# A change to a kernel

A Trainium2 kernel in Tile. Each change is traced through the code before it is run; then its result is given, and at the end why.

## The inputs

From the reference program:

~~~python
D_MODEL = 1024
BATCH = 1
SEQ = 256
DEPTH = 1
CHUNK = 64
Q_BLOCK = 128
N_MEM = 256
MIX_WIDTH = D_MODEL
FOX_WIDTH = MIX_WIDTH // 2
HGRN_WIDTH = MIX_WIDTH - FOX_WIDTH
FOX_HEAD_DIM = 64
FOX_HEADS = FOX_WIDTH // FOX_HEAD_DIM
HGRN_KEY_DIM = 128
HGRN_HEADS = HGRN_WIDTH // HGRN_KEY_DIM
HGRN_VAL_DIM = HGRN_WIDTH // HGRN_HEADS
X_HEADS = 4
X_HEAD_DIM = D_MODEL // X_HEADS
D_FF = 4 * D_MODEL
EPS = 1e-6
SPLITS = (FOX_WIDTH, FOX_WIDTH, FOX_WIDTH, FOX_HEADS, HGRN_WIDTH, HGRN_WIDTH, HGRN_WIDTH, HGRN_WIDTH)
IN_COLS = sum(SPLITS)
MEM_TOKENS = 256
N_MEM_HEADS = 4
DH_MEM = 128
MEM_WIDTH = N_MEM_HEADS * DH_MEM
N_DIFF_HEADS = 8
DH_DIFF = 64
DIFF_Q_WIDTH = N_DIFF_HEADS * 2 * DH_DIFF
DIFF_V_WIDTH = N_DIFF_HEADS * 2 * DH_DIFF
POOL_WINDOWS = (2, 4, 8, 16)
POOL_GROUPS = len(POOL_WINDOWS)
POOL_GROUP_WIDTH = 128
POOL_WIDTH = POOL_GROUPS * POOL_GROUP_WIDTH
N_BRANCHES = 3
D_FF_2 = 2816
CONV_WIDTH = 3
NORM_EPS = 1e-6
_drawn_inputs = setup_inputs
def setup_inputs(seed=0):
    out = dict(first_inputs(seed))
    for name, value in second_inputs(seed + 1).items():
        if name != "x":
            out[name + "_2"] = value
    return out
def setup_inputs(seed=0):
    import zlib
    import numpy as np
    out = dict(_drawn_inputs(seed))
    spreads = {}
    factors = {'norm_mix_g': 2.892,
     'hgrn_lb_logits': 8.0,
     'hgrn_norm_g': 5.323,
     'norm_x_g': 8.0,
     'norm_mem_g': 8.0,
     'lambda_q1_2': 64.0,
     'lambda_k1_2': 3.225,
     'lambda_q2_2': 22.04,
     'norm_mem_2': 8.0,
     'conv_b_2': 3.411,
     'norm_ff_g': 8.0,
     'lambda_k2_2': 8.0,
     'subln_g_2': 8.0,
     'pool_scale_2': 8.0}
    for name, (base, spread) in spreads.items():
        noise = np.random.default_rng([zlib.crc32(name.encode()), seed]).standard_normal(out[name].shape)
        drawn = base * np.exp(spread * noise) if base else spread * noise
        out[name] = __import__('jax').numpy.asarray(drawn.astype(out[name].dtype))
    for name, factor in factors.items():
        out[name] = (out[name] * factor).astype(out[name].dtype)
    return out
~~~

## The kernel

This version passes the check below. Parts that the changes do not touch are left out, as marked.

~~~python
from contextlib import ExitStack
import numpy as np
import concourse.bass as bass
import concourse.tile as tile
from concourse import mybir
from concourse.masks import make_identity
from concourse._compat import with_exitstack
F32 = mybir.dt.float32
F32R = mybir.dt.float32r
BF16 = mybir.dt.bfloat16
U8 = mybir.dt.uint8
AF = mybir.ActivationFunctionType
ALU = mybir.AluOpType
AX = mybir.AxisListType
P = 128
T = 256
D = 1024
EPS = 1e-6
NEG = -1e30
LEVELS = (1, 2, 4, 8, 16, 32)
N_RAW = 3
N_SPLIT = 6
HALVES = (slice(0, 512), slice(512, D))
TILES = (slice(0, P), slice(P, 3 * P))
class Granule:
    def __init__(self, src, nk, ncol, by_col):
        self.src, self.nk, self.ncol, self.by_col = src, nk, ncol, by_col
        self.raw, self.parts = None, [None, None]
@with_exitstack
def two_blocks(ctx: ExitStack, tc: tile.TileContext, a: dict, out: bass.AP):
    nc = tc.nc
    ctx.enter_context(tc.manual_schedule(engines={mybir.EngineType.PE}))
    const = ctx.enter_context(tc.tile_pool(name="const", bufs=1))
    wraw = ctx.enter_context(tc.tile_pool(name="wraw", bufs=N_RAW))
    wspl = ctx.enter_context(tc.tile_pool(name="wspl", bufs=N_SPLIT))
    gpool = ctx.enter_context(tc.tile_pool(name="gpool", bufs=2))
    ppool = ctx.enter_context(tc.tile_pool(name="ppool", bufs=2))
    small = ctx.enter_context(tc.tile_pool(name="small", bufs=16))
    dram = ctx.enter_context(tc.tile_pool(name="dram", bufs=1, space=bass.MemoryType.DRAM))
    psum = ctx.enter_context(tc.tile_pool(name="psum", bufs=2, space=bass.MemoryType.PSUM))
    V, S, G, PE = nc.vector, nc.scalar, nc.gpsimd, nc.tensor
    uid = [0]
    def nm(base):
        uid[0] += 1
        return f"{base}_{uid[0]}"
    h = const.tile([P, 2, D], F32, name="h")
    xh = const.tile([P, 8, T], F32, name="xh")
    xl = const.tile([P, 8, T], F32, name="xl")
    mh = const.tile([P, 8, T], F32, name="mh")
    ml = const.tile([P, 8, T], F32, name="ml")
    eh = const.tile([P, 8, T], F32, name="eh")
    el = const.tile([P, 8, T], F32, name="el")
    R = [const.tile([P, 2048], F32, name=f"r{i}") for i in range(6)]
    XT, MT, ME = (xh, xl), (mh, ml), (eh, el)
    def mm_t():
        return psum.tile([P, 512], F32, tag="mm", name=nm("mm"))
    def tp_t():
        return psum.tile([P, 512], F32, tag="tp", name=nm("tp"))
    def s_t():
        return psum.tile([P, 512], F32, tag="s", name=nm("s"), bufs=4)
    def sm_t():
        return small.tile([P, 8], F32, tag="sm", name=nm("sm"))
    def p_t():
        return ppool.tile([P, 768], F32, tag="P", name=nm("P"))
    def pt_t():
        return ppool.tile([P, 768], F32, tag="PT", name=nm("PT"))
    def r32(ap):
        return ap.bitcast(F32R)
    def gain(name):
        g = gpool.tile([P, D], F32, tag="g", name=nm("g"))
        ap = a[name]
        row = ap if len(ap.shape) == 2 else ap.rearrange("(o d) -> o d", o=1)
        nc.sync.dma_start(g, row.to_broadcast([P, D]))
        return g
    stream = []
    prog = []
    later = []
    at_dma, at_split, n_used = [0], [0], [0]
    def feed():
        while at_dma[0] < len(stream) and at_split[0] >= 2 * (at_dma[0] - N_RAW + 1):
            g = stream[at_dma[0]]
            g.raw = wraw.tile([P, g.nk, g.ncol], F32, tag="w", name=nm("w"))
            src = g.src.rearrange("(k p) c -> p k c", p=P)
            nc.sync.dma_start(g.raw, src)
            at_dma[0] += 1
    def split_next(pieces=None, low=V):
        g, i = stream[at_split[0] // 2], at_split[0] % 2
        if g.by_col:
            c = g.ncol // 2
            src, shape = g.raw[:, :, i * c:(i + 1) * c], [P, g.nk, c]
        else:
            k = g.nk // 2
            src, shape = g.raw[:, i * k:(i + 1) * k, :], [P, k, g.ncol]
        hi = wspl.tile(shape, F32R, tag="wh", name=nm("wh"))
        lo = wspl.tile(shape, F32R, tag="wl", name=nm("wl"))
        g.parts[i] = (hi, lo)
        at_split[0] += 1
        if pieces is None:
            S.copy(hi, src)
            low.tensor_tensor(lo, src, hi.bitcast(F32), op=ALU.subtract)
        else:
            k = shape[1] // 2
            for p in (np.s_[:, 0:k, :], np.s_[:, k:, :]):
                def piece(p=p):
                    S.copy(hi[p], src[p])
                    V.tensor_tensor(lo[p], src[p], hi[p].bitcast(F32), op=ALU.subtract)
                pieces.append(piece)
        feed()
    def pump(lead=N_SPLIT - 1):
        if at_split[0] < 2 * len(stream) and at_split[0] < n_used[0] + lead:
            split_next()
    def part(g, i, low=V):
        while g.parts[i] is None:
            assert at_split[0] < n_used[0] + N_SPLIT
            split_next(low=low)
        return g.parts[i]
    def release():
        n_used[0] += 1
    def place(fn, gran=None, pieces=()):
        if gran is not None:
            stream.append(gran)
        prog.append((fn, list(pieces)))
    def run(units, at=None):
        at = at or {}
        for i, (fn, gran) in enumerate(units):
            place(fn, gran, at.get(i, ()))
    def do(*pieces):
        prog.append((None, list(pieces)))
    def emit():
        for fn, pieces in prog:
            evac = fn() if fn is not None else None
            todo = later[:]
            later.clear()
            for f in todo:
                f()
            if fn is not None:
                pump()
            if evac is not None:
                evac()
            for f in pieces:
                f()
    def then(*fns):
        def go():
            fns[0]()
            if fns[1:]:
                then(*fns[1:])
        later.append(go)
    def mm3(o, lh, ll, rh, rl, first, last, rl_last=False):
        PE.matmul(o, lh, rh, start=first, stop=False)
        if rl_last:
            PE.matmul(o, ll, rh, start=False, stop=False)
        PE.matmul(o, lh, rl, start=False, stop=last and rl_last)
        if not rl_last:
            PE.matmul(o, ll, rh, start=False, stop=last)
    def a_units(src, xt, evac, nk=8):
        g = Granule(src, nk, 2048 // nk, True)
        st = {}
        def block(o, b, w, c):
            for k in range(nk):
                mm3(o[:, b * T:(b + 1) * T], w[0][:, k, c], w[1][:, k, c],
                    r32(xt[0][:, k, :]), r32(xt[1][:, k, :]), k == 0, k == nk - 1)
        def unit(i):
            w = part(g, i)
            if nk == 8:
                if i == 0:
                    st["o"] = mm_t()
                block(st["o"], i, w, slice(0, P))
                release()
                return (lambda: evac(0, st["o"])) if i else None
            else:
                o = mm_t()
                for b in range(2):
                    block(o, b, w, slice(b * P, (b + 1) * P))
                release()
                return lambda: evac(i, o)
        return [(lambda: unit(0), g), (lambda: unit(1), None)]
    def b_part(w, xt, t, k0, o, first, last):
        tok = slice(t * P, (t + 1) * P)
        for k in range(2):
            mm3(o, r32(xt[0][:, k0 + k, tok]), r32(xt[1][:, k0 + k, tok]), w[0][:, k, :], w[1][:, k, :],
                first and k == 0, last and k == 1)
    def b_units(src, xt, evac):
        gs_ = [Granule(src[kq * 512:(kq + 1) * 512, :], 4, 512, False) for kq in range(2)]
        st = {}
        def unit(i):
            if i == 0:
                st["o"] = [mm_t(), mm_t()]
            w = part(gs_[i // 2], i % 2)
            for t in range(2):
                b_part(w, xt, t, 2 * i, st["o"][t], i == 0, i == 3)
            release()
            def ev():
                for t in range(2):
                    evac(t, st["o"][t])
            return ev if i == 3 else None
        return [(lambda i=i: unit(i), gs_[i // 2] if i % 2 == 0 else None) for i in range(4)]
    def cols(w, c0, g):
        return w[:, c0 + g * 256:c0 + (g + 1) * 256]
    def ev_to(dst, scale=None):
        def ev(i, o):
            if scale is None:
                V.tensor_copy(dst, o)
            else:
                S.mul(dst, o, scale)
        return ev
    def grid(w, c0, n, dst, scale=None, xt=XT):
        u = []
        for g in range(n):
            u += a_units(cols(w, c0, g), xt, ev_to(dst[:, g * 512:(g + 1) * 512], scale))
        return u
    def rows(w, c0, n, dst, xt=XT):
        u = []
        for i in range(n):
            u += b_units(w[:, c0 + i * 512:c0 + (i + 1) * 512], xt,
                         lambda t, o, i=i: (V.tensor_copy if t else S.copy)(dst[:, t, i * 512:(i + 1) * 512], o))
        return u
    half = const.tile([P, 1], F32, name="half")
    one = const.tile([P, 1], F32, name="one")
    def power(v, n):
        r = sm_t()
        G.tensor_tensor(r[:, :n], v[:, :n], half.to_broadcast([P, n]), op=ALU.pow)
        return r
    def square(src, acc, eng=S):
        junk = small.tile([P, 512], BF16, tag="junk", name=nm("junk"), bufs=2)
        if eng is S:
            S.activation(junk, src, AF.Square, scale=1.0 / 32, accum_out=acc)
        else:
            V.scalar_tensor_tensor(junk, src, 1.0 / 1024, src, op0=ALU.mult, op1=ALU.mult, accum_out=acc)
    def rstd_row(ss):
        v = sm_t()
        V.tensor_scalar(v[:, 0:1], ss[:, 0:1], ss[:, 1:2], EPS, op0=ALU.add, op1=ALU.add)
        return power(v, 1)
    def scale_row(dst, src, r, g):
        for n in range(2):
            V.scalar_tensor_tensor(dst[:, HALVES[n]], src[:, HALVES[n]], r[:, 0:1], g[:, HALVES[n]],
                                   op0=ALU.mult, op1=ALU.mult)
    def xn_half(t):
        return R[4][:, t * D:(t + 1) * D]
    def split_to(dst, sl, src, scale=None):
        hi, lo = dst
        if scale is None:
            S.copy(r32(hi[sl]), src)
            V.tensor_tensor(r32(lo[sl]), src, hi[sl], op=ALU.subtract)
        else:
            S.activation(r32(hi[sl]), src, AF.Copy, scale=scale)
            V.scalar_tensor_tensor(r32(lo[sl]), src, scale, hi[sl], op0=ALU.mult, op1=ALU.subtract)
    def turn_rows(xn, t, dst, tile=tp_t):
        for c in range(2):
            o = tile()
            for k in range(4):
                kk = 4 * c + k
                PE.transpose(o[:, k * P:(k + 1) * P], xn[:, kk * P:(kk + 1) * P], ident)
            split_to(dst, np.s_[:, 4 * c:4 * c + 4, t * P:(t + 1) * P],
                     o.rearrange("p (k t) -> p k t", k=4))
    def turn_causal(pm):
        o = tp_t()[:, 0:384]
        for i in range(3):
            PE.transpose(o[:, i * P:(i + 1) * P], pm[:, i * P:(i + 1) * P], ident)
        return o
# ... lines 260 to 279 left out
        def norm():
            V.reciprocal(rs[:, 0:2], sums[:, 0:2])
            for t in range(2):
                V.tensor_scalar(pm[:, t, :], pm[:, t, :], rs[:, t:t + 1], None, op0=ALU.mult)
        then(norm)
        return pm
    def turn_full(pm):
        o = tp_t()
        for m in range(2):
            for t in range(2):
                PE.transpose(o[:, m * T + t * P:m * T + (t + 1) * P], pm[:, t, m * P:(m + 1) * P], ident)
        pt = pt_t()[:, 0:512]
        S.copy(pt, o)
        return pt.rearrange("p (m t) -> p m t", m=2)
    class Heads:
        def __init__(self, score, turn, pv):
            self.f, self.p, self.t = (score, turn, pv), {}, {}
        def S(self, i):
            def go():
                self.p[i] = self.f[0](i)
            return go
        def T(self, i):
            def go():
                self.t[i] = self.f[1](self.p.pop(i))
            return go
        def V(self, i):
            def go():
                self.f[2](i, self.t.pop(i))
            return go
    class Tail:
        def __init__(self, t, o, g):
            self.t, self.o, self.g, self.ss = t, o, g, sm_t()
            self.h, self.x = h[:, t, :], xn_half(t)
        def half(self, n):
            hn = self.h[:, HALVES[n]]
            V.tensor_tensor(hn, self.o[n], hn, op=ALU.add)
            self.sum_times(hn, n)
        def sum_times(self, src, n):
            square(src, self.ss[:, n:n + 1])
            if n:
                self.r = rstd_row(self.ss)
            self.times(src, n, 0)
        def times(self, src, n, i):
            V.tensor_tensor(self.x[:, HALVES[n]], src, self.g[i][:, HALVES[n]], op=ALU.mult)
        def scale(self, dst, r):
            for n in range(2):
                V.tensor_scalar(dst[:, HALVES[n]], self.x[:, HALVES[n]], r[:, 0:1], None, op0=ALU.mult)
        def renorm(self):
            ss = sm_t()
            for n in range(2):
                square(self.h[:, HALVES[n]], ss[:, n:n + 1])
            r = rstd_row(ss)
            for n in range(2):
                self.times(self.h[:, HALVES[n]], n, 1)
            self.scale(self.x, r)
        def finish(self):
            self.scale(self.x, self.r)
        def turn(self):
            turn_rows(self.x, self.t, XT)
    class BlockEnd(Tail):
        def finish(self):
            self.scale(self.h, self.r)
            self.renorm()
    class PostNorm(Tail):
        def half(self, n):
            self.sum_times(self.o[n], n)
        def scale(self, dst, r):
            V.tensor_scalar(dst[:, HALVES[0]], self.x[:, HALVES[0]], r[:, 0:1], None, op0=ALU.mult)
            S.mul(dst[:, HALVES[1]], self.x[:, HALVES[1]], r[:, 0:1])
        def add(self, c):
            V.scalar_tensor_tensor(self.h[:, c], self.x[:, c], self.r[:, 0:1], self.h[:, c],
                                   op0=ALU.mult, op1=ALU.add)
        def finish(self):
            for n in range(2):
                self.add(HALVES[n])
            self.renorm()
# ... lines 356 to 366 left out
    def end_stage(tails, close, fill, lead=None):
        def first():
            for _ in range(2):
                pump(N_SPLIT)
            close(0)()
            tails()[0].finish()
        def second():
            close(1)()
            tails()[1].finish()
# ... lines 376 to 382 left out
    def out_stage(src, xt, tail, gains, fill=(), at=None, lead=None):
        at = at or {}
        held = (2, 3) if lead is not None else ()
# ... lines 386 to 404 left out
        def close(t):
            def go():
                for n, j in ([(0, j) for j in held] if t else []) + [(1, j) for j in range(4)]:
                    if held and (t, n, j) == (1, 1, 3):
                        st["tails"][0].turn()
                    b_part(part(gr[n, j // 2], j % 2), xt, t, 2 * j, st["o"][t][n], j == 0, j == 3)
                    if t == 1:
                        release()
                    if t == 1 and n == 0 and j == 3:
                        st["tails"][t].half(0)
                st["tails"][t].half(1)
            return go
        end_stage(lambda: st["tails"], close, fill, lead)
    def ffn(ng, up, w_down, tail, gains, fill=(), hold=2, ahead=2):
        st = {}
        ups = [up(i) for i in range(ng)]
        gr = [Granule(w_down[i * 256:(i + 1) * 256, :], 2, D, False) for i in range(ng)]
        def start():
            st["o"] = [[s_t(), s_t()] for _ in range(2)]
            st["g"] = gains()
            st["tails"] = [tail(t, st["o"][t], st["g"]) for t in range(2)]
        def down(i, k, t, n):
            w, y = part(gr[i], k), ups[i][1]
            tok = slice(t * P, (t + 1) * P)
            mm3(st["o"][t][n], r32(y[0][:, k, tok]), r32(y[1][:, k, tok]),
                w[0][:, 0, HALVES[n]], w[1][:, 0, HALVES[n]], i == 0 and k == 0, i == ng - 1 and k == 1)
        def unit(i, k):
            for t in range(2):
                for n in range(2):
                    down(i, k, t, n)
            release()
        for i in range(-ahead, ng):
            if i == 0:
                do(start)
            if i + ahead < ng:
                run(ups[i + ahead][0])
            if i < 0:
                continue
            if i < ng - hold:
                for k in range(2):
                    place(lambda i=i, k=k: unit(i, k), gr[i] if k == 0 else None)
            else:
                stream.append(gr[i])
        def close(t):
            def go():
                for n in range(2):
                    for i in range(ng - hold, ng):
                        for k in range(2):
                            down(i, k, t, n)
                            if t == 1 and n == 1:
                                release()
                    st["tails"][t].half(n)
            return go
        end_stage(lambda: st["tails"], close, fill)
    ident = const.tile([P, P], F32, name="ident")
    causal = const.tile([P, T], BF16, name="causal")
    dist = const.tile([P, T], F32, name="dist")
    lvl = const.tile([P, 512], U8, name="lvl")
    vt = const.tile([P, 190], F32, name="vt")
    lamv = const.tile([P, 4, 64], F32, name="lamv")
    lam = const.tile([P, 4], F32, name="lam")
    lbc = const.tile([P, 8], F32, name="lbc")
    fbias = const.tile([8, 1], F32, name="fbias")
    cnt = const.tile([P, 4, 16], F32, name="cnt")
    pw = const.tile([P, 4, P], F32, name="pw")
    negF = dram.tile([8, T], F32, name="negF")
    nlam = lam[:, 2:3]
    pool_scale = vt[:, 8:12]
    conv_b = vt[:, 12:56]
    conv_w = (vt[:, 102:146], vt[:, 146:190], vt[:, 56:100])
    hgrn_g = vt[:, 100:101]
    subln_g = vt[:, 101:102]
    w_in = a["w_in"][0]
    rt = const.tile([P, 2], F32, name="rt")
    rB = R[3][:, 1792:2048]
    rB2 = rB.unsqueeze(1).to_broadcast([P, 2, T])
    def start():
        xin = a["x"][0].rearrange("(t p) d -> p t d", p=P)
        grow = R[5][0:8, 0:P]
        nc.scalar.dma_start(grow, a["norm_mix_g"][0].rearrange("(k p) -> k p", p=P))
        w0 = stream[0]
        w0.raw = wraw.tile([P, w0.nk, w0.ncol], F32, tag="w", name=nm("w"))
        src = w0.src.rearrange("(k p) c -> p k c", p=P)
        nc.sync.dma_start(h[:, 0, :], xin[:, 0, :])
        for k in range(2):
            nc.sync.dma_start(w0.raw[:, k, :], src[:, k, :])
        nc.sync.dma_start(h[:, 1, :], xin[:, 1, :])
        nc.sync.dma_start(w0.raw[:, 2:4, :], src[:, 2:4, :])
        at_dma[0] = 1
        feed()
        V.memset(half, -0.5)
        V.memset(one, 1.0)
        make_identity(nc, ident)
        g = const.tile([P, 8], F32, name="g8")
        o = mm_t()[:, 0:P]
        for _ in range(8):
            PE.matmul(o, ident, ident, start=True, stop=True)
        go = mm_t()[:, 0:8]
        PE.transpose(go, grow, ident[0:8, 0:8])
        V.tensor_copy(g, go)
        pieces = []
        for _ in range(2):
            split_next(pieces)
        def turn(t):
            o = [s_t(), s_t()]
            for k in range(8):
                PE.transpose(o[k // 4][:, k % 4 * P:(k % 4 + 1) * P], h[:, t, k * P:(k + 1) * P], ident)
            for k in range(8):
                split_to(XT, np.s_[:, k, t * P:(t + 1) * P], o[k // 4][:, k % 4 * P:(k % 4 + 1) * P], g[:, k:k + 1])
                if k % 2 and len(pieces) > 2 * (1 - t):
                    pieces.pop(0)()
        for t in range(2):
            turn(t)
            fv_part(0, t)
        release()
        ss = [sm_t(), sm_t()]
        for t in range(2):
            for n in range(2):
                square(h[:, t, HALVES[n]], ss[t][:, n:n + 1], (S, V)[n])
            V.tensor_copy(rt[:, t:t + 1], rstd_row(ss[t])[:, 0:1])
        st1 = ppool.tile([P, 768], F32, tag="P", name="st1")
        st2 = ppool.tile([P, 768], F32, tag="P", name="st2")
        nc.sync.dma_start(st1[0:8, :P], a["hgrn_lb_logits"].rearrange("l (c p) -> (l c) p", p=P))
        nc.sync.dma_start(st1[8:12, :P], a["pool_scale_2"][0].rearrange("(c p) -> c p", p=P))
        nc.sync.dma_start(st1[12:56, :P], a["conv_b_2"][0].rearrange("(c p) -> c p", p=P))
        nc.sync.dma_start(st1[56:100, :P], a["conv_w_2"][0, 2].rearrange("(c p) -> c p", p=P))
        nc.sync.dma_start(st1[100:101, :P], a["hgrn_norm_g"])
        nc.sync.dma_start(st1[101:102, :P], a["subln_g_2"])
        nc.sync.dma_start(st2[0:88, :P], a["conv_w_2"][0, 0:2].rearrange("l (c p) -> (l c) p", p=P))
        lvlf = ppool.tile([P, 768], F32, tag="PT", name="lvlf")
        def vectors():
            pv = tp_t()
            PE.transpose(pv[:, 0:102], st1[0:102, :P], ident[0:102, 0:102])
            PE.transpose(pv[:, 102:190], st2[0:88, :P], ident[0:88, 0:88])
            V.tensor_copy(vt, pv[:, 0:190])
            lb, oml, lbt, lbm = sm_t(), sm_t(), sm_t(), sm_t()
            V.tensor_tensor(lbm[:, 0:4], vt[:, 0:4], vt[:, 4:8], op=ALU.max)
            V.tensor_tensor(lbt[:, 0:4], vt[:, 0:4], lbm[:, 0:4], op=ALU.subtract)
            V.tensor_tensor(lbt[:, 4:8], vt[:, 4:8], lbm[:, 0:4], op=ALU.subtract)
            S.activation(lb, lbt, AF.Exp)
            V.tensor_tensor(oml[:, 0:4], lb[:, 0:4], lb[:, 4:8], op=ALU.add)
# ... lines 546 to 548 left out
        def tables():
            V.tensor_copy(lvl, lvlf[:, 0:512])
            V.tensor_scalar(causal, dist, -1000.0, NEG, op0=ALU.is_lt, op1=ALU.mult)
            G.memset(attn, 0.0)
        def row_factors():
            ones, diag = R[4][:, 0:P], R[4][:, P:3 * P]
            G.memset(ones, 1.0)
            for t in range(2):
                V.tensor_scalar(diag[:, t * P:(t + 1) * P], ident, rt[:, t:t + 1], None, op0=ALU.mult)
            o = s_t()[:, 0:T]
            PE.matmul(o, ones, diag, start=True, stop=True)
            V.tensor_copy(rB, o)
        def load_tables():
            nc.sync.dma_start(lvlf[:, 0:512], a["c_lvl"])
            nc.sync.dma_start(fbias, a["fox_f_bias"].rearrange("o h -> h o"))
            nc.sync.dma_start(dist, a["c_dist"])
        def load_later():
            for i, n in enumerate(("lambda_q1_2", "lambda_q2_2", "lambda_k1_2", "lambda_k2_2")):
                nc.sync.dma_start(lamv[:, i, :], a[n].to_broadcast([P, 64]))
            nc.sync.dma_start(cnt, a["c_cnt"])
            nc.sync.dma_start(pw, a["pool_w_2"][0].rearrange("g c d -> c g d"))
        def difference():
            V.tensor_tensor(lamv[:, 0:2, :], lamv[:, 0:2, :], lamv[:, 2:4, :], op=ALU.mult)
            V.tensor_reduce(lam[:, 0:2], lamv[:, 0:2, :], axis=AX.X, op=ALU.add)
            S.activation(lam[:, 0:2], lam[:, 0:2], AF.Exp)
            V.tensor_tensor(nlam, lam[:, 1:2], lam[:, 0:1], op=ALU.subtract)
            V.tensor_scalar(nlam, nlam, -0.2, None, op0=ALU.add)
        start.vectors, start.tables, start.difference = vectors, tables, difference
        start.load_tables, start.load_later, start.row_factors = load_tables, load_later, row_factors
    def start_in_order():
        with tc.manual_schedule():
            start()
    stream.append(Granule(w_in[0:512, 1024:1544], 4, 520, False))
    do(start_in_order)
    f_, q_ = R[0][:, 0:1024], R[0][:, 1024:2048]
    k_, gs = R[1][:, 0:1024], R[1][:, 1024:2048]
    fq = R[2][:, 0:1024].rearrange("p (j t) -> p j t", j=4)
    fk = R[2][:, 1024:2048].rearrange("p (j t) -> p j t", j=4)
    fv = R[3][:, 0:1024].rearrange("p (t c) -> p t c", t=2)
    gi = R[3][:, 1024:2048].rearrange("p (t c) -> p t c", t=2)
    attn = R[4][:, 0:1024]
    def ev_gf(g):
        def ev(i, o):
            s = slice(g * 512, (g + 1) * 512)
            V.tensor_tensor(f_[:, s].rearrange("p (b t) -> p b t", b=2), o.rearrange("p (b t) -> p b t", b=2), rB2,
                            op=ALU.mult)
            S.activation(f_[:, s], f_[:, s], AF.Sigmoid)
            def rest():
                for b in range(2):
                    j = 2 * g + b
                    sj = slice(j * T, (j + 1) * T)
                    V.tensor_scalar(f_[:, sj], f_[:, sj], lbc[:, 4 + j:5 + j], lbc[:, j:j + 1],
                                    op0=ALU.mult, op1=ALU.add)
                G.tensor_scalar(k_[:, s], f_[:, s], -1.0, 1.0, op0=ALU.mult, op1=ALU.add)
            then(rest)
        return ev
    def ev_token(dst, scale=None, silu=False):
        def ev(i, o):
            d, o = (x.rearrange("p (b t) -> p b t", b=2) for x in (dst, o))
            if scale is None:
                V.tensor_tensor(d, o, rB2, op=ALU.mult)
            else:
                V.scalar_tensor_tensor(d, o, scale, rB2, op0=ALU.mult, op1=ALU.mult)
            if silu:
                S.activation(dst, dst, AF.Silu)
        return ev
# ... lines 615 to 621 left out
    def chunks():
        return [(c * 4 + j, slice(j * T + c * P, j * T + (c + 1) * P)) for c in range(2) for j in range(4)]
    def later_blocks(b):
        s = s_t()
        for i, x in chunks():
            q2 = q_[:, x].rearrange("p (n two h) -> p n two h", two=2, h=b)[:, :, 1, :]
            o = s[:, i * 64:(i + 1) * 64].rearrange("p (n h) -> p n h", h=b)
            if b == 64:
                PE.matmul(o[0:64, 0, :], k_[:, x.start:x.start + 64], q2[:, 0, :], start=True, stop=True)
            else:
                PE.matmul(o, k_[:, x], q2, start=True, stop=True)
        return s
    def decay(b):
        n = 512 // b
        f = "p (n two h) -> p n two h"
        tv = Tl[b].rearrange("p (n two) -> p n two", two=2)
        qr = q_.rearrange(f, two=2, h=b)[:, :, 1, :]
        kl = k_.rearrange(f, two=2, h=b)[:, :, 0, :]
        V.tensor_tensor(qr, qr, tv[:, :, 0:1].to_broadcast([P, n, b]), op=ALU.mult)
        V.tensor_tensor(kl, kl, tv[:, :, 1:2].to_broadcast([P, n, b]), op=ALU.mult)
        if b < 64:
            V.tensor_tensor(Tl[2 * b].unsqueeze(2), tv[:, :, 0:1], tv[:, :, 1:2], op=ALU.mult)
    def at_c(c):
        return attn[:, c * 512:(c + 1) * 512]
    def lev_diag():
        s = [s_t(), s_t()]
        for i, x in chunks():
            PE.matmul(s[i // 4][:, i % 4 * P:(i % 4 + 1) * P], k_[:, x], q_[:, x], start=True, stop=True)
        V.tensor_tensor(q_, q_, f_, op=ALU.mult)
        f = "p (g t) -> p g t"
        for c in range(2):
            V.copy_predicated(at_c(c).rearrange(f, g=4), lvl[:, 384:512].unsqueeze(1).to_broadcast([P, 4, P]),
                              s[c].rearrange(f, g=4))
# ... lines 655 to 666 left out
    def lev64():
        s = later_blocks(64)
        decay(64)
        V.tensor_copy(attn.rearrange("p (g t) -> p g t", g=8)[0:64, :, 64:P],
                      s[0:64, :].rearrange("p (g t) -> p g t", g=8))
    def lev128():
        s = s_t()
        for j in range(4):
            PE.matmul(s[:, j * P:(j + 1) * P], k_[:, j * T:j * T + P], q_[:, j * T + P:(j + 1) * T],
                      start=True, stop=True)
        S.copy(offd, s)
    levels = [lev_diag] + [lambda i=i: lev(i) for i in range(6)] + [lev64, lev128]
    def h_out(c):
        def go():
            o = s_t()
            for j in range(4):
                oj = o[:, j * P:(j + 1) * P]
                js = slice(j * P, (j + 1) * P)
                if c == 1:
                    PE.matmul(oj, offd[:, js], gi[:, 0, js], start=True, stop=False)
                PE.matmul(oj, at_c(c)[:, js], gi[:, c, js], start=(c == 0), stop=True)
            ss, v = sm_t(), sm_t()
            sq = pt_t()[:, 0:512]
            S.activation(sq, o, AF.Square)
            f = "p (j v) -> p j v"
            st = {}
            def sums():
                V.tensor_reduce(ss[:, 0:4], sq.rearrange(f, j=4), axis=AX.X, op=ALU.add)
                V.tensor_scalar(v[:, 0:4], ss[:, 0:4], 1.0 / P, EPS, op0=ALU.mult, op1=ALU.add)
                st["r"] = power(v, 4)
            def scale():
                V.tensor_tensor(at_c(c).rearrange(f, j=4), o.rearrange(f, j=4),
                                st["r"][:, 0:4].unsqueeze(2).to_broadcast([P, 4, P]), op=ALU.mult)
                G.tensor_tensor(at_c(c), at_c(c), gs[:, c * 512:(c + 1) * 512], op=ALU.mult)
            then(sums, scale)
        return go
    def h_turn(c):
        def go():
            o = tp_t()
            for j in range(4):
                PE.transpose(o[:, j * P:(j + 1) * P], at_c(c)[:, j * P:(j + 1) * P], ident)
            split_to(MT, np.s_[:, 4:8, c * P:(c + 1) * P], o.rearrange("p (k t) -> p k t", k=4), hgrn_g)
        return go
    ff = []
    fv_g = [stream[0], Granule(w_in[512:D, 1024:1544], 4, 520, False)]
    fv_o = []
    def fv_part(i, t):
        if len(fv_o) == t:
            fv_o.append((mm_t(), tp_t()))
        w = part(fv_g[i // 2], i % 2)
        tok = slice(t * P, (t + 1) * P)
        for k in range(2):
            for c in range(2):
                cs = slice(c * 260, (c + 1) * 260)
                mm3(fv_o[t][c][:, 0:260], r32(xh[:, 2 * i + k, tok]), r32(xl[:, 2 * i + k, tok]),
                    w[0][:, k, cs], w[1][:, k, cs], i == 0 and k == 0, i == 3 and k == 1, True)
    def fv_unit(i):
        for t in range(2):
            fv_part(i, t)
        release()
        def ev():
            for t in range(2):
                o, r = fv_o[t], rt[:, t:t + 1]
                ff.append(sm_t())
                for dst, src in ((fv[:, t, 0:260], o[0][:, 0:260]), (ff[t], o[1][:, 252:260]),
                                 (fv[:, t, 260:512], o[1][:, 0:252])):
                    if t:
                        V.tensor_scalar(dst, src, r, None, op0=ALU.mult)
                    else:
                        S.mul(dst, src, r)
        return ev if i == 3 else None
    fox_bias = [x.rearrange("p (e c) -> p e c", e=2) for x in
                (R[3][:, 1024:1792], R[0][:, 512:1280], R[0][:, 1280:2048], R[1][:, 0:768])]
    def forget():
        o = s_t()[0:8, 0:T]
        for t in range(2):
            PE.transpose(o[:, t * P:(t + 1) * P], ff[t], ident)
        z = p_t()[0:8, :].rearrange("p (i t) -> p i t", i=3)
        V.tensor_scalar(z[:, 0, :], o, fbias, None, op0=ALU.add)
# ... lines 746 to 750 left out
        def cum():
            V.tensor_tensor(z[:, 0, :], z[:, 1, :], z[:, 0, :], op=ALU.subtract)
            V.memset(z[:, 1, :], 0.0)
            V.tensor_tensor_scan(z[:, 2, :], z[:, 0, :], z[:, 1, :], 0.0, op0=ALU.add, op1=ALU.add)
        then(cum, lambda: nc.sync.dma_start(negF, z[:, 2, :]))
    def load_bias(*pairs):
        def go():
            for p in pairs:
                row = negF[2 * p:2 * p + 2, :].rearrange("(o e) t -> o e t", o=1)
                nc.sync.dma_start(fox_bias[p][:, :, 0:P], row[:, :, 0:P].to_broadcast([P, 2, P]))
                nc.sync.dma_start(fox_bias[p][:, :, P:3 * P], row.to_broadcast([P, 2, T]))
            def mask():
                for p in pairs:
                    for e in range(2):
                        b = fox_bias[p][:, e, :].rearrange("p (n s) -> p n s", n=3)[:, 0:3:2, :]
                        G.tensor_tensor(b, b, causal[:, P:T].unsqueeze(1).to_broadcast([P, 2, P]), op=ALU.add)
            then(lambda: None, mask)
        return go
    def fox_scores(p):
        s = [s_t(), s_t()]
        for t in range(2):
            tile = TILES[t]
# ... lines 773 to 777 left out
        def norm():
            rs = sm_t()
            V.reciprocal(rs[:, 0:4], sums[:, 0:4])
            for e in range(2):
                for i in range(2):
                    eng = V if i else G
                    eng.tensor_scalar(pm[:, e, TILES[i]], pm[:, e, TILES[i]], rs[:, 2 * e + i:2 * e + i + 1], 1.0,
                                      op0=ALU.mult, op1=ALU.mult)
        then(norm)
        return pm
    def fox_turn(pm):
        pt = pt_t().rearrange("p (e c) -> p e c", e=2)
        for e in range(2):
            o = turn_causal(pm[:, e, :])
            if e:
                V.tensor_copy(pt[:, e, :], o)
            else:
                S.copy(pt[:, e, :], o)
        return pt
    def fox_pv(p, pt):
        o = tp_t()[:, 0:T]
        for e in range(2):
            hd = 2 * p + e
            oe = o[64 * e:64 * e + 64, :]
            vs = slice(hd * 64, hd * 64 + 64)
            PE.matmul(oe[:, 0:P], fv[:, 0, vs], pt[:, e, 0:P], start=True, stop=True)
            PE.matmul(oe[:, P:T], fv[:, 0, vs], pt[:, e, P:T], start=True, stop=False)
            PE.matmul(oe[:, P:T], fv[:, 1, vs], pt[:, e, T:3 * P], start=False, stop=True)
        split_to(MT, np.s_[:, p, :], o)
# ... lines 807 to 809 left out
        def load():
            src = a[name][0].rearrange("(t p) d -> p t d", p=P)
            st["g"] = gain(gname)
            for t in range(2):
                nc.sync.dma_start(xs[t], src[:, t, :])
        def sums(t):
            def go():
                ss = sm_t()
                for n in range(2):
                    square(xs[t][:, HALVES[n]], ss[:, n:n + 1])
                def mean():
                    st["r"] = rstd_row(ss)
                then(mean, lambda: scale_row(xs[t], xs[t], st["r"], st["g"]))
            return go
# ... lines 824 to 842 left out
    at = {
        2: [lambda: start.load_tables()], 3: [lambda: start.row_factors()], 4: [lambda: start.vectors()], 5: [forget],
        8: [load_bias(0)], 7: [lambda: start.tables()], 11: [lambda: start.load_later()],
        13: [levels[0], m_load], 14: [levels[1]], 15: [levels[2], lambda: start.difference()], 16: [levels[3], m_s0],
        17: [levels[4]], 18: [levels[5], m_s1], 19: [levels[6]], 20: [levels[7]], 21: [levels[8], fox.S(0)],
        22: [load_bias(1, 2, 3)], 23: [fox.T(0)], 24: [fox.S(1)], 25: [fox.V(0), m_t0],
# ... lines 849 to 855 left out
    def x_scores(hd):
        s = s_t().rearrange("p (t m) -> p t m", t=2)
        for t in range(2):
            for c in range(2):
                j = 2 * hd + c
                PE.matmul(s[:, t, :], xq[:, j, t * P:(t + 1) * P], xkT[:, j, :], start=(c == 0), stop=(c == 1))
        return full_softmax(s)
    def x_pv(hd, pt):
        o = tp_t()
        for c in range(2):
            cs = slice(hd * 256 + c * P, hd * 256 + (c + 1) * P)
            for m in range(2):
                PE.matmul(o[:, c * T:(c + 1) * T], xv[:, m, cs], pt[:, m, :], start=(m == 0), stop=(m == 1))
        split_to(MT, np.s_[:, 2 * hd:2 * hd + 2, :], o.rearrange("p (c t) -> p c t", c=2))
# ... lines 870 to 882 left out
    def y_tiles(i):
        f = "p (q k t) -> p q k t"
        v = R[i % 4][:, 0:1024].rearrange(f, q=2, k=2)
        y = MT[i // 2 % 2].rearrange("p k t -> p (k t)")[:, i % 2 * 1024:(i % 2 + 1) * 1024].rearrange(f, q=2, k=2)
        return v[:, 0], v[:, 1], y[:, 0], y[:, 1]
    w1 = a["w1"][0]
    def up1(i):
        ra, tt, yh, yl = y_tiles(i)
        def ev(_, o):
            S.activation(ra, o.rearrange("p (k t) -> p k t", k=2), AF.Relu)
            S.activation(r32(yh), ra, AF.Square)
            G.tensor_tensor(tt, ra, ra, op=ALU.mult)
            then(lambda: V.tensor_tensor(r32(yl), tt, yh, op=ALU.subtract))
        return a_units(cols(w1, 0, i), XT, ev), (yh, yl)
    ffn(16, up1, a["w2"][0], BlockEnd, lambda: [gain("final_norm_g"), gain("norm_mix_pre_2")], fill_mv)
    w2i = a["w_in_2"][0]
    QM, UP, GT = 3584, 3072, 4096
# ... lines 900 to 907 left out
    def gates(br):
        u_ = []
        for g in range(4):
            dst = gate[:, g * 512:(g + 1) * 512]
            def ev(i, o, dst=dst):
                S.activation(dst, o, AF.Sigmoid)
            u_ += a_units(cols(w2i, GT + br * D, g), XT, ev)
        return u_
    def m_scores(hd):
        s = s_t().rearrange("p (t m) -> p t m", t=2)
        for t in range(2):
            PE.matmul(s[:, t, :], qm[:, hd, t * P:(t + 1) * P], mk[:, hd, :], start=True, stop=True)
        return full_softmax(s)
    def m_pv(hd, pt):
        o = tp_t()[:, 0:T]
        for m in range(2):
            PE.matmul(o, mv[:, m, hd * P:(hd + 1) * P], pt[:, m, :], start=(m == 0), stop=(m == 1))
        split_to((oh, ol), np.s_[:, hd, :], o)
    def pool_window(g):
        def go():
            w = 2 << g
            tmp = [R[4][:, 1024:1280], R[4][:, 1280:1536]]
            src = u[:, g, :]
            n, i = 1, 0
            while n < w:
                dst = pl[:, g, :] if 2 * n == w else tmp[i % 2]
                G.tensor_copy(dst[:, 0:n], src[:, 0:n])
                G.tensor_tensor(dst[:, n:T], src[:, n:T], src[:, 0:T - n], op=ALU.add)
                src = dst
                i += 1
                n *= 2
            d = pl[:, g, :]
            G.tensor_tensor(d[:, 0:16], d[:, 0:16], cnt[:, g, :], op=ALU.mult)
            then(lambda: None, lambda: V.scalar_tensor_tensor(d, d, 1.0 / w, u[:, g, :],
                                                              op0=ALU.mult, op1=ALU.subtract))
        return go
    def pool_mix(g):
        def go():
            o = tp_t()[:, 0:T]
            PE.matmul(o, pw[:, g, :], pl[:, g, :], start=True, stop=True)
            split_to((ph, pl_), np.s_[:, g, :], o, pool_scale[:, g:g + 1])
        return go
    def ev_branch(c0, first, final=False):
        def ev(i, o):
            s = slice(c0 + i * 512, c0 + (i + 1) * 512)
            if first:
                V.tensor_tensor(mix[:, s], o, gate[:, s], op=ALU.mult)
                return
            V.tensor_tensor(gate[:, s], o, gate[:, s], op=ALU.mult)
            G.tensor_tensor(mix[:, s], mix[:, s], gate[:, s], op=ALU.add)
            if final:
                j = s.start // T
                then(lambda: split_to(XT, np.s_[:, j:j + 2, :], mix[:, s].rearrange("p (k t) -> p k t", k=2)))
        return ev
    def branch(w, xt, first):
        u_ = []
        for c in range(2):
            u_ += a_units(w[:, c * 512:(c + 1) * 512], xt, ev_branch(c * D, first), nk=4)
        return u_
# ... lines 967 to 978 left out
    def d_scores(hd):
        bias = small.tile([P, T], BF16, tag="bias", name=nm("bias"), bufs=2)
# ... lines 981 to 1001 left out
    def d_turn_p(pm):
        o = turn_causal(pm[:, 0, :])
        pt = pt_t()[:, 0:384]
        S.copy(pt, o)
        return pt
    def d_pv(hd, pt):
        o = tp_t()[:, 0:T]
        hs = slice(hd * P, (hd + 1) * P)
        PE.matmul(o[:, 0:P], pt[:, 0:P], vd[:, 0, hs], start=True, stop=True)
        PE.matmul(o[:, P:T], pt[:, P:T], vd[:, 0, hs], start=True, stop=False)
        PE.matmul(o[:, P:T], pt[:, T:3 * P], vd[:, 1, hs], start=False, stop=True)
        V.tensor_copy(ao[:, :, hs], o.rearrange("p (t v) -> p t v", t=2))
    def d_norm(q4):
        def go():
            hs = slice(q4 * 512, (q4 + 1) * 512)
            ss, v = sm_t(), sm_t()
            f = "p (j v) -> p j v"
            sq = [qd[:, q4 * D + t * 512:q4 * D + (t + 1) * 512] for t in range(2)]
            for t in range(2):
                S.activation(sq[t], ao[:, t, hs], AF.Square)
            st = {}
            def sums():
                for t in range(2):
                    V.tensor_reduce(ss[:, 4 * t:4 * t + 4], sq[t].rearrange(f, j=4), axis=AX.X, op=ALU.add)
                V.tensor_scalar(v, ss, 1.0 / P, EPS, op0=ALU.mult, op1=ALU.add)
                st["r"] = power(v, 8)
            def scale():
                r = st["r"]
                V.tensor_scalar(r, r, 0.8, None, op0=ALU.mult)
                for t in range(2):
                    av = ao[:, t, hs].rearrange(f, j=4)
                    V.tensor_tensor(av, av, r[:, 4 * t:4 * t + 4].unsqueeze(2).to_broadcast([P, 4, P]), op=ALU.mult)
            then(sums, scale)
        return go
    def d_turn(q4, t):
        def go():
            o = tp_t()
            for j in range(4):
                c = q4 * 512 + j * P
                PE.transpose(o[:, j * P:(j + 1) * P], ao[:, t, c:c + P], ident)
            split_to(MT, np.s_[:, 4 * q4:4 * q4 + 4, t * P:(t + 1) * P], o.rearrange("p (k t) -> p k t", k=4),
                     subln_g)
        return go
# ... lines 1045 to 1066 left out
    g_psum = [[None, None], [None, None]]
    def lead(t, turn):
        def unit():
            for c in range(2):
                g_psum[c][t] = s_t() if c else mm_t()
                n = 2 if c else 4
                for i in range(n):
                    if t == 0 and (c, i) == (1, 1):
                        turn()
                    b_part(part(g_lead[2 * c + i // 2], i % 2, G if (c, i) == (0, 3) else V), XT, t, 2 * i, g_psum[c][t],
                           i == 0, i == 3)
                    if t == 1:
                        release()
            return lambda: S.copy(g_rows[:, 0, t, :], g_psum[0][t])
        prog.append((unit, []))
        if t == 0:
            stream.extend(g_lead[0:3])
    def lead_rest(i):
        def unit():
            w = part(g_lead[3], i)
            for t in range(2):
                b_part(w, XT, t, 4 + 2 * i, g_psum[1][t], False, i == 1)
            release()
            def evac():
                for t in range(2):
                    S.copy(g_rows[:, 1, t, :], g_psum[1][t])
            return evac if i else None
        return unit
    out_stage(a["w_out_2"][0], XT, PostNorm, lambda: [gain("norm_mix_post_2"), gain("norm_ffn_pre_2")], lead=lead)
    def conv(o, y, j0):
        for b in range(2):
# ... lines 1098 to 1106 left out
    def up2(i):
        yg, yv, yh, yl = y_tiles(i)
        def ev_g(_, o):
            conv(o, yg, 2 * i)
            then(lambda: S.activation(yg, yg, AF.Gelu_apprx_tanh))
        def ev_v(_, o):
            conv(o, yv, 22 + 2 * i)
            G.tensor_tensor(yv, yg, yv, op=ALU.mult)
            def split():
                S.copy(r32(yh), yv)
                V.tensor_tensor(r32(yl), yv, yh, op=ALU.subtract)
            then(lambda: None, split)
        def turn_g():
            o = tp_t()
            for b in range(2):
                for t in range(2):
                    PE.transpose(o[:, b * T + t * P:b * T + (t + 1) * P],
                                 g_rows[:, i // 2, t, (i % 2 * 2 + b) * P:(i % 2 * 2 + b + 1) * P], ident)
            ev_g(0, o)
        units = a_units(cols(wu, F2, i), XT, ev_v)
        if i < 4:
            if i == 1:
                units = [(lead_rest(0), g_lead[3]), (lead_rest(1), None)] + units
            first = units[0][0]
            units[0] = (lambda: (first(), turn_g)[1], units[0][1])
            return units, (yh, yl)
        return a_units(cols(wu, 0, i), XT, ev_g) + units, (yh, yl)
    ffn(11, up2, a["w_down_2"][0], Last, lambda: [gain("norm_ffn_post_2")])
    emit()
def _constants():
    t = np.arange(P)[:, None]
    d = t + P - np.arange(T)[None, :]
    dist = np.where(d >= 0, -d, -1e38).astype(np.float32)
    lvl = np.zeros((P, 512), np.float32)
    for i, b in enumerate(LEVELS):
        pair = np.repeat(np.arange(64 // b), b)[None, :]
        lvl[:, 64 * i:64 * (i + 1)] = (t // b) == 2 * pair
    lvl[:, 384:512] = np.eye(P)
    cnt = np.zeros((P, 4, 16), np.float32)
    for g in range(4):
        w = 2 << g
        cnt[:, g, :] = w / np.minimum(np.arange(16) + 1, w)
    return {"c_dist": dist, "c_lvl": lvl, "c_cnt": cnt}
_INS = ['x', 'mem', 'norm_mix_g', 'w_in', 'fox_f_bias', 'hgrn_lb_logits', 'hgrn_norm_g', 'w_out',
# ... lines 1151 to 1155 left out
def kernel(**inputs):
    import numpy as _np
    import concourse.bacc as _bacc
    import concourse.tile as _tile
    from concourse import mybir as _mybir
    from concourse.bass_utils import run_bass_kernel_spmd as _run
    nc = _bacc.Bacc("TRN2", target_bir_lowering=False, num_devices=1)
    arrays, args = {}, {}
    values = {name: inputs[name] for name in _INS}
    values.update(_constants())
    for name, value in values.items():
        v = _np.ascontiguousarray(value)
        arrays[f"in_{name}_dram"] = v
        args[name] = nc.dram_tensor(
            f"in_{name}_dram", v.shape, _mybir.dt.from_np(v.dtype), kind="ExternalInput").ap()
    out = nc.dram_tensor("out_0_dram", (1, T, D), F32, kind="ExternalOutput").ap()
    with _tile.TileContext(nc) as tc:
        two_blocks(tc, args, out)
    r = _run(nc, [arrays], core_ids=[0])
    return r.results[0]["out_0_dram"]
~~~

## The check

Each version is built for the chip and then run in the instruction-level simulator with its race detector on. The run must end, and the outputs must be finite and agree with the reference within bounds. A version can fail by a data race, a semaphore race, a deadlock, NaN or inf, wrong values, a read of memory that it has not written, or a refusal by the build. The simulator fills memory that was never written with NaN and refuses most reads of bytes that still belong to an earlier tile. Tile gives a tile its slot at its first write; tiles of one tag take their slots in the order in which the code first writes them, while other ready work may be reordered; a deadlock over slots is found when the kernel is built.

## Change 1, to the kernel above

~~~diff
--- before.py
+++ after.py
@@ -1,4 +1,4 @@
-from contextlib import ExitStack
+from contextlib import ExitStack, contextmanager, nullcontext
 import numpy as np
 import concourse.bass as bass
 import concourse.tile as tile
@@ -103,7 +103,7 @@
             for p in (np.s_[:, 0:k, :], np.s_[:, k:, :]):
                 def piece(p=p):
                     S.copy(hi[p], src[p])
-                    V.tensor_tensor(lo[p], src[p], hi[p].bitcast(F32), op=ALU.subtract)
+                    low.tensor_tensor(lo[p], src[p], hi[p].bitcast(F32), op=ALU.subtract)
                 pieces.append(piece)
         feed()
     def pump(lead=N_SPLIT - 1):
@@ -126,19 +126,39 @@
             place(fn, gran, at.get(i, ()))
     def do(*pieces):
         prog.append((None, list(pieces)))
-    def emit():
-        for fn, pieces in prog:
-            evac = fn() if fn is not None else None
-            todo = later[:]
-            later.clear()
-            for f in todo:
-                f()
-            if fn is not None:
-                pump()
-            if evac is not None:
-                evac()
-            for f in pieces:
-                f()
+    ordered = (mybir.EngineType.Activation, mybir.EngineType.DVE, mybir.EngineType.Pool,
+               mybir.EngineType.SP)
+    @contextmanager
+    def in_order():
+        body = nc.cur_bb.bb.instructions
+        n = len(body)
+        yield
+        body = nc.cur_bb.bb.instructions
+        last = {}
+        for i, ins in enumerate(body):
+            if ins.engine not in ordered:
+                continue
+            if i >= n and ins.engine in last:
+                tc.add_manual_dep(ins, last[ins.engine].name,
+                                  mybir.DependencyInfo(mybir.DependencyClass.NoSync, mybir.DependencyReason.DATA),
+                                  reason="in_order")
+            last[ins.engine] = ins
+    def emit(first=0):
+        for i, (fn, pieces) in enumerate(prog):
+            with (in_order() if i < first else nullcontext()):
+                evac = fn() if fn is not None else None
+                todo = later[:]
+                later.clear()
+                for f in todo:
+                    f()
+                if fn is not None and i >= first:
+                    pump()
+                if evac is not None:
+                    evac()
+                if fn is not None and i < first:
+                    pump()
+                for f in pieces:
+                    f()
     def then(*fns):
         def go():
             fns[0]()
@@ -478,7 +498,18 @@
     rt = const.tile([P, 2], F32, name="rt")
     rB = R[3][:, 1792:2048]
     rB2 = rB.unsqueeze(1).to_broadcast([P, 2, T])
+    def turned(t, k):
+        return start.xo[k % 4][:, (2 * t + k // 4) * P:(2 * t + k // 4 + 1) * P]
+    def split_x(i, t):
+        for k in (2 * i, 2 * i + 1):
+            split_to(XT, np.s_[:, k, t * P:(t + 1) * P], turned(t, k), start.g[:, k:k + 1])
+    def factor(t):
+        ss = sm_t()
+        for n in range(2):
+            square(h[:, t, HALVES[n]], ss[:, n:n + 1], (S, V)[n])
+        V.tensor_copy(rt[:, t:t + 1], rstd_row(ss)[:, 0:1])
     def start():
+        start.xo = [s_t() for _ in range(4)]
         xin = a["x"][0].rearrange("(t p) d -> p t d", p=P)
         grow = R[5][0:8, 0:P]
         nc.scalar.dma_start(grow, a["norm_mix_g"][0].rearrange("(k p) -> k p", p=P))
@@ -493,6 +524,7 @@
         at_dma[0] = 1
         feed()
         V.memset(half, -0.5)
+        S.copy(rt[:, 0:1], half)
         V.memset(one, 1.0)
         make_identity(nc, ident)
         g = const.tile([P, 8], F32, name="g8")
@@ -502,26 +534,23 @@
         go = mm_t()[:, 0:8]
         PE.transpose(go, grow, ident[0:8, 0:8])
         V.tensor_copy(g, go)
+        start.g = g
         pieces = []
-        for _ in range(2):
-            split_next(pieces)
-        def turn(t):
-            o = [s_t(), s_t()]
+        for low in (V, G):
+            split_next(pieces, low)
+        for t in range(2):
             for k in range(8):
-                PE.transpose(o[k // 4][:, k % 4 * P:(k % 4 + 1) * P], h[:, t, k * P:(k + 1) * P], ident)
-            for k in range(8):
-                split_to(XT, np.s_[:, k, t * P:(t + 1) * P], o[k // 4][:, k % 4 * P:(k % 4 + 1) * P], g[:, k:k + 1])
-                if k % 2 and len(pieces) > 2 * (1 - t):
-                    pieces.pop(0)()
-        for t in range(2):
-            turn(t)
+                PE.transpose(turned(t, k), h[:, t, k * P:(k + 1) * P], ident)
+            split_x(0, t)
+            if t == 0:
+                for piece in pieces[0:2]:
+                    piece()
             fv_part(0, t)
         release()
-        ss = [sm_t(), sm_t()]
-        for t in range(2):
-            for n in range(2):
-                square(h[:, t, HALVES[n]], ss[t][:, n:n + 1], (S, V)[n])
-            V.tensor_copy(rt[:, t:t + 1], rstd_row(ss[t])[:, 0:1])
+        split_x(1, 0)
+        pieces[2]()
+        split_x(1, 1)
+        pieces[3]()
         st1 = ppool.tile([P, 768], F32, tag="P", name="st1")
         st2 = ppool.tile([P, 768], F32, tag="P", name="st2")
         nc.sync.dma_start(st1[0:8, :P], a["hgrn_lb_logits"].rearrange("l (c p) -> (l c) p", p=P))
@@ -575,11 +604,8 @@
             V.tensor_scalar(nlam, nlam, -0.2, None, op0=ALU.add)
         start.vectors, start.tables, start.difference = vectors, tables, difference
         start.load_tables, start.load_later, start.row_factors = load_tables, load_later, row_factors
-    def start_in_order():
-        with tc.manual_schedule():
-            start()
     stream.append(Granule(w_in[0:512, 1024:1544], 4, 520, False))
-    do(start_in_order)
+    do(start)
     f_, q_ = R[0][:, 0:1024], R[0][:, 1024:2048]
     k_, gs = R[1][:, 0:1024], R[1][:, 1024:2048]
     fq = R[2][:, 0:1024].rearrange("p (j t) -> p j t", j=4)
@@ -724,6 +750,10 @@
         for t in range(2):
             fv_part(i, t)
         release()
+        if i < 3:
+            for t in range(2):
+                split_x(i + 1, t)
+            factor(i - 1)
         def ev():
             for t in range(2):
                 o, r = fv_o[t], rt[:, t:t + 1]
@@ -1132,7 +1162,7 @@
             return units, (yh, yl)
         return a_units(cols(wu, 0, i), XT, ev_g) + units, (yh, yl)
     ffn(11, up2, a["w_down_2"][0], Last, lambda: [gain("norm_ffn_post_2")])
-    emit()
+    emit(9)
 def _constants():
     t = np.arange(P)[:, None]
     d = t + P - np.arange(T)[None, :]
~~~

### Trace

1. Hunks, in order.
   - Imports gain `contextmanager` and `nullcontext`.
   - `piece` in `split_next` uses `low` in place of `V`; this touches tags `wh`/`wl`.
   - `in_order` adds same-engine NoSync edges on ACT, DVE, Pool and SP. `emit(first)` wraps the first entries in it and, for those, moves `pump()` after the evacuation.
   - `turned`, `split_x` and `factor` are new: PSUM tag `s` (four banks), `XT`, `rt`, and tags `sm` and `junk`.
   - `start` creates `start.xo`, adds `S.copy(rt[:, 0:1], half)` and `start.g`, gives the second split `low=G`, and interleaves transposes, splits and `fv_part`.
   - `start_in_order` goes, so `do(start)` runs under the outer PE-only manual schedule.
   - `fv_unit` adds `split_x(i + 1, t)` and `factor(i - 1)` for i < 3.
   - `emit(9)` is the call.

2. Do the new transposes collide in the four banks? `start.xo[k % 4][:, (2 * t + k // 4) * P:...]`: for t=0, k=0..3 take column block 0 of banks 0..3 and k=4..7 take block 1. For t=1 they take blocks 2 and 3. The 16 blocks are distinct and end at column 512. Transposes start and finish on their own and nothing accumulates in these banks, so cleared written-bits cost nothing; the Trainium skill's PSUM page says `first_mm` clears bits and not data. Earlier blocks survive.

3. Are the same banks touched by two engines at once? For t=1, PE writes banks 0 and 1 while `split_x(0, 0)` may be reading them, through ACT `S.activation` and DVE `scalar_tensor_tensor`. The skill says such overlap is an error by bank and quadrant. All accesses go through one tile per bank, and the generated dependencies serialise same-bank pairs of different engines. No hand-made semaphore is involved.

4. Does a later `s_t()` reclaim a bank while `xo` is still to be read? Tag `s` has four slots, all taken by `xo`, each held until its own tile's last read. The last read is `split_x(3, t)` in `fv_unit(2)`. The next printed users are `row_factors` under key 3 and `forget` under key 5. The list that places the `fv_unit`s is left out. However, `fv_o` holds both `mm` and both `tp` slots until the `evac` of `fv_unit(3)`, so units using `mm` cannot sensibly stand between. `load_tables` at key 2 takes no PSUM. The printed lines give no conflict.

5. Is each `XT` slice written before its matmul? `fv_part(i, t)` reads k = 2i and 2i+1.
   - i=0: `split_x(0, t)` immediately precedes `fv_part(0, t)` in `start`.
   - i=1: `split_x(1, 0)` and `split_x(1, 1)` are at the end of `start`.
   - i=2: written inside `fv_unit(1)`.
   - i=3: k=6,7 written inside `fv_unit(2)`.

   Sixteen slices are written in all, each once, with the gain column `start.g[:, k:k + 1]` copied from `go` beforehand.

6. Are weight pieces made before use? Granule 0 has shape [P, 4, 520]; each half is [P, 2, 520] and each piece one k row. `pieces[0:2]` fill part 0 between `split_x(0, 0)` and `fv_part(0, 0)`. `pieces[2]` and `pieces[3]` fill part 1 before `fv_unit(1)`. The GpSimd subtraction reads `src` and `hi` in SBUF and writes `lo` in SBUF, so PSUM is not involved. The closure takes `low` from its own `split_next` call, so V and G stay separate.

7. `feed()` runs inside the second `split_next`, with at_split = 2 and at_dma = 3, so 2 >= 2*(3-2) holds. The load of granule 3 is emitted, needing the slot of granule 0 before the four pieces that read granule 0 are emitted. Can the SP order now close a cycle? The SP instructions chained after that load are the `st1`/`st2` loads and later ones. The pieces need granule 0's own loads, both ahead on SP. The splits between them on ACT and DVE need `h[:, 0, :]`, `h[:, 1, :]` and `grow`: the `h` loads are ahead on SP and `grow` is on the ACT queue. No piece waits on an SP instruction behind granule 3. The slot's release depends on all accessors, so the load waits rather than overwriting.

8. Do ordered entries 1 to 8 wait on something later in code? `pump` requires at_split < n_used + 5. After `start`, at_split = 2 and n_used = 1; after `fv_unit(1)`, n_used = 2 and split 2 is made; after `fv_unit(2)`, split 3. At at_split = 4, `feed` loads granule 4 into granule 1's slot, whose splits 2 and 3 are already emitted. A split s takes the slot of s-6, used by PE earlier, because s-6 < n_used-1. Moving `pump` after the evacuation changes only emission order, and the following unit still finds its part. A chain that follows code order with backward waits has no cycle here.

9. Is the edge direction right? `tc.add_manual_dep(ins, last[ins.engine].name, ...)` has the later instruction as source and the earlier as target, the same sense as an edge "to" an earlier instruction. It is NoSync, so it supplies order but no completion. Does anything lose completion by it? DVE read-after-write is not protected by DRAIN, by the skill's VectorE page, so the data edges must stay. Nothing in the change removes them; the manual edge is an addition. How an existing synchronising edge to the same predecessor is merged with it is builder behaviour that the printed lines do not show, and remains a residual risk.

10. `rt`: `S.copy(rt[:, 0:1], half)` reads `half` after `V.memset(half, -0.5)`, and the later `V.tensor_copy` overwrites it, a tracked WAW. `factor(0)` is in `fv_unit(1)` and `factor(1)` in `fv_unit(2)`. The printed readers, `rt[:, t:t + 1]` in the `ev` of `fv_unit(3)` and the diagonals in `row_factors`, come after. The placeholder -0.5 never reaches an output.

11. `factor` takes three `sm` tiles of 16 per call and two `junk` tiles of two. `factor(1)` reuses the two `junk` slots after `factor(0)`'s single writes. `h` is loaded and unmodified at that stage. The squares and row scales keep their old formulas, so values agree.

12. `mm`: the warm-up tile and `go` are finished by `V.tensor_copy(g, go)`; then `fv_o` takes both slots. PE order is t=0 transposes, `fv_part(0,0)`, t=1 transposes, `fv_part(0,1)`. The accumulating groups lie in `mm` and `tp` banks, never in `xo`.

13. Weighing: no fault follows from the printed lines. The riskiest new access is the late read of `xo` by `split_x(3, t)`, closed by the next `s_t()` being `row_factors` at key 3, after `factor` and the last split. The early load of granule 3 is closed by the release depending on all four pieces. What remains is how the builder treats the added edges. The forecast is that the version passes.

Verdict before the run: it passes the check (chance of passing: 77 in 100).

### Result

The version passed the check.

## Why change 1 passed

A near version deadlocked:

~~~text
DeadlockException: Deadlock detected!
Tile w_10_143 (needed by I-144, InstDMACopy from kernel.py::84) is waiting for a slot of tag 'w' of pool 'wraw' (bufs=3); all of that tag's slots are held by w_1_109, w_2_115, w_3_117.
Tile s_17_179 (needed by I-183, InstMatmult from kernel.py::543) is waiting for a slot of tag 's' of pool 'psum' (bufs=4); all of that tag's slots are held by s_11_145, s_12_146, s_13_147, s_14_148.
Tile g_278_1990 (needed by I-1991, InstDMACopy from kernel.py::73) is waiting for a slot of tag 'g' of pool 'gpool' (bufs=2); all of that tag's slots are held by g_227_1691, g_83_712.
[cut]
~~~

From that version to this one:

~~~diff
--- before.py
+++ after.py
@@ -499,8 +499,9 @@
     rB = R[3][:, 1792:2048]
     rB2 = rB.unsqueeze(1).to_broadcast([P, 2, T])
+    def turned(t, k):
+        return start.xo[k % 4][:, (2 * t + k // 4) * P:(2 * t + k // 4 + 1) * P]
     def split_x(i, t):
         for k in (2 * i, 2 * i + 1):
-            split_to(XT, np.s_[:, k, t * P:(t + 1) * P], start.xo[t][k % 4][:, k // 4 * P:(k // 4 + 1) * P],
-                     start.g[:, k:k + 1])
+            split_to(XT, np.s_[:, k, t * P:(t + 1) * P], turned(t, k), start.g[:, k:k + 1])
     def factor(t):
         ss = sm_t()
@@ -509,5 +510,5 @@
         V.tensor_copy(rt[:, t:t + 1], rstd_row(ss)[:, 0:1])
     def start():
-        start.xo = []
+        start.xo = [s_t() for _ in range(4)]
         xin = a["x"][0].rearrange("(t p) d -> p t d", p=P)
         grow = R[5][0:8, 0:P]
@@ -539,8 +540,6 @@
             split_next(pieces, low)
         for t in range(2):
-            xo = [s_t() for _ in range(4)]
             for k in range(8):
-                PE.transpose(xo[k % 4][:, k // 4 * P:(k // 4 + 1) * P], h[:, t, k * P:(k + 1) * P], ident)
-            start.xo.append(xo)
+                PE.transpose(turned(t, k), h[:, t, k * P:(k + 1) * P], ident)
             split_x(0, t)
             if t == 0:
~~~

The most fragile place is tag `s` during `start`. Its four slots are all taken by `start.xo = [s_t() for _ in range(4)]`, and the last reads of two of these tiles come only with `split_x(3, t)` in `fv_unit(2)`. `turned(t, k)` keeps this right: t=0 uses column blocks 0 and 1 of each bank and t=1 uses blocks 2 and 3, so 16 blocks of 128 columns fit in four banks and no fifth tile is requested.

The near version called `xo = [s_t() for _ in range(4)]` once per `t`, eight tiles in all. Its message shows `s_17_179`, needed by an `InstMatmult`, waiting while `s_11_145` to `s_14_148` hold every slot: likely the first t=1 transpose against the t=0 set. The first t=0 bank holds k=0 and k=4, and k=4 is read only by `split_x(2, 0)` in `fv_unit(1)`. `in_order` chains that read behind `split_x(0, 1)`, which needs the t=1 transposes. That closes a cycle.

The waits of `w_10_143` and `g_278_1990` are likely consequences: `pieces[2]` and `pieces[3]` also sit behind the blocked splits. The deciding rule, from the code and the message, is that a slot is freed only after its tile's last access.

The trace in hindsight. The forecast was right. Steps 2 and 4 decided it together: 16 distinct blocks in four banks, and all four `s` slots taken by `xo`, the last of them held until `split_x(3, t)`. Neither spells out the cycle that a second set of tiles would close inside `start`.

No step's conclusion proved false, but two details were wrong. Step 7 calls granule 0's loads "both", while `start` issues three (rows 0 and 1 singly, then `2:4`), all ahead on SP. Step 5's "immediately precedes" overlooks `pieces[0:2]`, which for t=0 stand between `split_x(0, 0)` and `fv_part(0, 0)`. Recounted: at_split = 2 and at_dma = 3 at the early load, n_used = 3 after `fv_unit(2)`, and three `sm` tiles per `factor`.

Step 4 guessed at the left-out placement of the units ("cannot sensibly stand between"), and step 8 relied on it. Step 9 guessed the edge sense and left the merging of edges open. The result settles these doubts for the build and the simulator; no chip run is shown.

To carry over. When a change postpones reads of PSUM tiles and also fixes engine order, count the tag's tiles live at each new first write. Then check that no held tile's last read is chained behind work that needs the waiting tile.
